# A change to a kernel

A Trainium2 kernel in raw Bass. Each change is traced through the code before it is run; then its result is given, and at the end why.

## The inputs

From the reference program:

~~~python
D_MODEL = 1024
BATCH = 1
SEQ = 512
DEPTH = 2
DEC_BATCH = 1
DEC_SEQ = 32
PAST_LEN = 512
CHUNK = 64
N_RET_HEADS = 4
RET_DK = 128
RET_DV = 256
RET_ROPE_THETA = 10000.0
N_DIFF_HEADS = 8
DIFF_HD = 64
DIFF_ROT = DIFF_HD // 4
ROPE_THETA = 500000.0
Q_BLOCK = 128
D_FF = 2816
CONV_W = 3
EPS = 1e-6
RET_QK = N_RET_HEADS * RET_DK
RET_V = N_RET_HEADS * RET_DV
DIFF_W = N_DIFF_HEADS * 2 * DIFF_HD
SPLITS = (RET_QK, RET_QK, RET_V, RET_V, DIFF_W, DIFF_W, DIFF_W, D_MODEL, D_MODEL)
IN_W = sum(SPLITS)
kernel_name = 'hybrid_retention_diffattn_streaming_step'
_drawn_inputs = setup_inputs
def setup_inputs(seed: int = 0) -> dict:
    key = jax.random.key(seed)
    ks = jax.random.split(key, 24)
    def nrm(k, shape, scale):
        return jax.random.normal(k, shape, jnp.float32) * scale
    return {
        'x_prompt': nrm(ks[0], (BATCH, SEQ, D_MODEL), 1.0),
        'x_sample': nrm(ks[1], (DEC_BATCH, DEC_SEQ, D_MODEL), 1.0),
        'cache_k': nrm(ks[2], (DEPTH, DEC_BATCH, PAST_LEN, N_DIFF_HEADS, 2 * DIFF_HD), 1.0),
        'cache_v': nrm(ks[3], (DEPTH, DEC_BATCH, PAST_LEN, N_DIFF_HEADS, 2 * DIFF_HD), 1.0),
        'state_ret': nrm(ks[4], (DEPTH, DEC_BATCH, N_RET_HEADS, RET_DK, RET_DV), 0.5),
        'state_conv': nrm(ks[5], (DEPTH, DEC_BATCH, CONV_W - 1, 2 * D_FF), 1.0),
        'norm1_g': 1.0 + nrm(ks[6], (DEPTH, D_MODEL), 0.05),
        'w_in': nrm(ks[7], (DEPTH, D_MODEL, IN_W), D_MODEL ** -0.5),
        'ret_norm_g': 1.0 + nrm(ks[8], (DEPTH, RET_DV), 0.05),
        'q_norm_g': 1.0 + nrm(ks[9], (DEPTH, DIFF_HD), 0.05),
        'k_norm_g': 1.0 + nrm(ks[10], (DEPTH, DIFF_HD), 0.05),
        'lambda_q1': nrm(ks[11], (DEPTH, DIFF_HD), 0.1),
        'lambda_k1': nrm(ks[12], (DEPTH, DIFF_HD), 0.1),
        'lambda_q2': nrm(ks[13], (DEPTH, DIFF_HD), 0.1),
        'lambda_k2': nrm(ks[14], (DEPTH, DIFF_HD), 0.1),
        'diff_norm_g': 1.0 + nrm(ks[15], (DEPTH, 2 * DIFF_HD), 0.05),
        'w_branch_a': nrm(ks[16], (DEPTH, RET_V, D_MODEL), RET_V ** -0.5),
        'w_branch_b': nrm(ks[17], (DEPTH, DIFF_W, D_MODEL), DIFF_W ** -0.5),
        'w_out': nrm(ks[18], (DEPTH, D_MODEL, D_MODEL), D_MODEL ** -0.5),
        'norm2_g': 1.0 + nrm(ks[19], (DEPTH, D_MODEL), 0.05),
        'w_up': nrm(ks[20], (DEPTH, D_MODEL, 2 * D_FF), D_MODEL ** -0.5),
        'conv_w': nrm(ks[21], (DEPTH, CONV_W, 2 * D_FF), CONV_W ** -0.5),
        'conv_b': nrm(ks[22], (DEPTH, 2 * D_FF), 0.02),
        'w_down': nrm(ks[23], (DEPTH, D_FF, D_MODEL), D_FF ** -0.5),
    }
def setup_inputs(seed=0):
    import zlib
    import numpy as np
    out = dict(_drawn_inputs(seed))
    spreads = {}
    factors = {'conv_b': 2.787}
    for name, (base, spread) in spreads.items():
        noise = np.random.default_rng([zlib.crc32(name.encode()), seed]).standard_normal(out[name].shape)
        drawn = base * np.exp(spread * noise) if base else spread * noise
        out[name] = __import__('jax').numpy.asarray(drawn.astype(out[name].dtype))
    for name, factor in factors.items():
        out[name] = (out[name] * factor).astype(out[name].dtype)
    return out
~~~

## The kernel

This version passes the check below. Parts that the changes do not touch are left out, as marked.

~~~python
from contextlib import ExitStack, contextmanager
import numpy as np
import concourse.bass as bass
from concourse import mybir
F32 = mybir.dt.float32
F32R = mybir.dt.float32r
ALU = mybir.AluOpType
ACT = mybir.ActivationFunctionType
AX = mybir.AxisListType.X
ds = bass.ds
P = 128
DEPTH = 2
D_MODEL = 1024
SEQ = 512
DEC = 32
PAST = 512
TOK = SEQ + DEC
HALF = TOK // 2
NT = SEQ // P
TILES = NT + 1
# ... lines 21 to 27 left out
KC = D_MODEL // P
UC = 256
# ... lines 30 to 32 left out
FB = FT // 2
# ... lines 34 to 62 left out
        np.eye(P, dtype=f), rc.reshape(P, -1), rs.reshape(P, -1), dc.reshape(P, -1), dsn.reshape(P, -1),
# ... lines 64 to 86 left out
        self.phase = "P"
# ... lines 88 to 95 left out
        self.layer, self.phase, self.index, self.here, self.waited = None, "end", None, {}, {}
# ... lines 97 to 99 left out
        self.phase, self.here, self.last, self.waited = phase, {}, None, {}
# ... lines 101 to 116 left out
    def at(self, sem, key=None, k=None):
        if k is None:
            k = self.known.keys[(self.phase, sem, key)] if self.known else 1
        k = max(k, self.waited.get(sem, k))
        if sem in self.pending and k > self.waited[sem]:
            self.settle()
        self.waited[sem] = k
        self.pending.add(sem)
        if self.known is None:
            return self.handles(sem), 1
        c = self.known
        if self.phase == "P":
            return self.handles(sem), k
        value = c.per.get("P", {}).get(sem, 0) + k
        if self.phase == "end":
            return self.handles(sem), value + DEPTH * c.layer(sem)
        value += c.start(self.phase).get(sem, 0)
        if c.layer(sem):
            value = self.layer * c.layer(sem) + value
        each = c.per.get(self.phase, {}).get(sem, 0)
        if self.index is not None and each:
            value = self.index * each + value
        return self.handles(sem), value
    def own(self):
        sem, k = self.last or (self.step, self.here.get(self.step, 0))
        return self.at(sem, k=k)
    def up(self, sem, key=None, n=1):
        self.pending.clear()
        self.here[sem] = self.here.get(sem, 0) + n
        if key is not None:
            assert (self.phase, sem, key) not in self.seen.keys, (self.phase, sem, key)
            self.seen.keys[(self.phase, sem, key)] = self.here[sem]
        if n == 1:
            self.last = (sem, self.here[sem])
        return self.handles(sem), n
# ... lines 152 to 159 left out
def program(nc, A, known):
# ... lines 161 to 163 left out
    with ctx:
# ... lines 165 to 171 left out
        acc = sb("acc", [P, TOK])
# ... lines 173 to 182 left out
        hl1 = sb("hl1", [P, KC, 2, TOK], F32R)
        xs = sb("xs", [P, KC, 2, DEC], F32R)
# ... lines 185 to 189 left out
        at = 0
# ... lines 191 to 213 left out
        rstd = sb("rstd", [P, 60])
        ssr = sb("ssr", [P, TILES, RET_HEADS])
        rest = sb("rest", [DEC, UC])
# ... lines 217 to 222 left out
        rawq = sb("rawq", [P, TILES, UC], F32, base)
        rk = rawq
        with ExitStack() as s:
            qz = sb("qz", [P, 2, 2 * TOK], F32, s)
            kdT = sb("kdT", [P, 2, TOK], F32, s)
            vd = sb("vd", [P, TILES, UC], F32, s)
            rawk = sb("rawk", [P, TILES, UC], F32, s)
# ... lines 230 to 238 left out
            sums = sb("sums", [P, 2, 2], F32, s)
# ... lines 240 to 250 left out
        with ExitStack() as s:
# ... lines 252 to 254 left out
            hl2 = sb("hl2", [P, KC, 2, TOK], F32R, s)
# ... lines 256 to 258 left out
            up = sb("up", [P, 2, 2, GP + 2], F32, s)
# ... lines 260 to 264 left out
        ps = ctx.enter_context(nc.psum_tensor("ps", [P, 4096], F32))
# ... lines 266 to 272 stand in the diff
            return ps[0:rows, BANK[bank] + off:BANK[bank] + off + n]
        UNITS = dict(S=1, D=4, R=11, M=16, F=FB + KC, G=FB + KC)
        FIRST = dict(S=0, D=1, R=17, M=28, F=44, G=55)
        LEN = dict(S=[UNIT], D=[UNIT] * 4, R=[UNIT] * 11, M=[UNIT] * 16, F=[UNIT] * FB + [DU] * KC, G=[UNIT] * FB + [DU] * KC)
# ... lines 277 to 290 left out
        def column(l, v):
            return vecs[:, ds(l, 1), v:v + 1].rearrange("p a b -> p (a b)")
        NORM2, RET_G, NEXT_NORM1 = KC, 2 * KC, 2 * KC + 3
        CUT = [(c, None) for c in range(KC - 1)] + [(KC - 1, 0), (KC - 1, 1)]
# ... lines 295 to 305 left out
        def sync_program(S):
# ... lines 307 to 368 left out
            e.wait_ge(*S.at("kv_out", k=0))
# ... lines 370 to 372 left out
            e.wait_ge(*S.at("w_ready", k=0))
        def pool_program(S):
            e = S.e
            def lo(phase, j):
                n = prep_len(phase, j)
                s = slot(phase, j)
# ... lines 379 to 384 stand in the diff
                e.tensor_tensor(rstd[:, at:at + n], ms[:, at:at + n], mhalf[:, at:at + n], ALU.pow).then_inc(
                    *S.up("pool_step", ("rstd", key)))
            def norm_power(bank):
                e.wait_ge(*S.at(f"dve_free_{bank}", "mean"))
                e.tensor_tensor(rs1[:, :], ms5[:, :], mhalf[:, 0:TILES], ALU.pow).then_inc(*S.up("rs_ready", "rstd"))
            S.prime("w_ready", 2)
            S.prime("pool_step", 1)
            e.memset(mhalf[:, :], -0.5).then_inc(*S.up("pool_step"))
            e.memset(one[:, :], 1.0).then_inc(*S.up("pool_step", "one"))
            lo("P", 0)
            with S.layers() as l:
                with S.body("S"):
# ... lines 397 to 399 left out
                    e.memset(rawq[:, NT, :], 0.0).then_inc(*S.up("pool_step", "zeroed"))
                    e.memset(rawk[:, NT, :], 0.0).then_inc(*S.up("pool_step"))
                    e.memset(odif[:, NT, :], 0.0).then_inc(*S.up("pool_step"))
                    e.memset(nmax[:, :, :], 0.0).then_inc(*S.up("pool_step"))
                    e.wait_ge(*S.own())
                    S.settle()
                    e.memset(qz[DIFF_HD:P, :, 0:TOK], 0.0).then_inc(*S.up("pool_step"))
                    e.wait_ge(*S.own())
# ... lines 408 to 414 stand in the diff
                    lo("D", 2)
                    power(20, "k")
                    lo("D", 3)
                    lo("D", 4)
                with S.body("R"):
                    for j in range(1, UNITS["R"] + 1):
                        lo("R", j)
                        if j % 3 == 2:
                            h = j // 3
                            e.wait_ge(*S.at("dve_step", ("ms", "ret", h)))
                            e.tensor_tensor(rsr[:, :], msr[:, :], mhalf[:, 0:TILES], ALU.pow).then_inc(*S.up("pool_step", ("rstd", "ret", h)))
# ... lines 426 to 440 left out
        def pe_program(S):
# ... lines 442 to 455 left out
            def mm_bank():
                tile[0] += 1
                return f"mm{(tile[0] - 1) % 2}"
# ... lines 459 to 464 left out
            def t_tile(j, col, half, X, act=0, dve=0, bank=None, chunk=None, last=None):
# ... lines 466 to 469 left out
                for c in range(KC):
                    w0 = c * UC + col * P
                    hi, lo = (X[:, c, v, half * HALF:(half + 1) * HALF] for v in (0, 1))
                    wh, wl = whi[:, s, w0:w0 + P], wlo[:, s, w0:w0 + P]
                    if chunk:
                        chunk(c, half)
                    e.matmul(out, wh, hi, start=(c == 0), stop=False)
                    e.matmul(out, wh, lo, start=False, stop=False)
                    ins = e.matmul(out, wl, hi, start=False, stop=(c == KC - 1))
                keys = [("T", j, col, half)] + ([("end", j)] if (col and half if last is None else last) else [])
# ... lines 480 to 486 stand in the diff
                ins.then_inc(*S.up("st_ready", "stats"))
            def spread(bank, other):
                acquire(other)
                acquire(bank, dve=1)
                e.wait_ge(*S.at("rs_ready", "rstd" if S.phase == "F" else None, None if S.phase == "F" else 0))
                for m in range(TILES):
                    r = ROWS[m]
# ... lines 494 to 501 stand in the diff
                    for c in range(KC):
                        hi, lo = (X[:, c, v, m * P:(m + 1) * P] for v in (0, 1))
                        wh, wl = (w[:, slot(S.phase, j), c * UC:(c + 1) * UC] for w in (whi, wlo))
                        if chunk:
                            chunk(c, int(m > 1))
                        e.matmul(out, hi, wh, start=(c == 0), stop=False)
                        e.matmul(out, hi, wl, start=False, stop=False)
                        ins = e.matmul(out, lo, wh, start=False, stop=(c == KC - 1))
                    ready(ins, ("N", j, m))
                else:
                    out = pv(bank, 2 * DEC, UC)
                    for c in range(KC):
                        st = XS[:, c, :, :].rearrange("p v s -> p (v s)")
# ... lines 515 to 527 stand in the diff
                        after(m)
# ... lines 529 to 535 left out
            S.prime("o_ready", 1)
            S.prime("t_ready", 1)
            S.prime("s_ready", 1)
            e.wait_ge(*S.at("pool_step", "one"))
# ... lines 540 to 549 stand in the diff
                            out = pv(S_BANKS[m], P, UC)
                            hi, lo = (hl1[:, c, v, m * P:(m + 1) * P] for v in (0, 1))
                            wh, wl = (w[:, 0, c * UC:(c + 1) * UC] for w in (whi, wlo))
                            e.matmul(out, hi, wh, start=(c == 0), stop=False)
                            e.matmul(out, hi, wl, start=False, stop=False)
# ... lines 555 to 560 stand in the diff
                        st = xs[:, c, :, :].rearrange("p v s -> p (v s)")
# ... lines 562 to 572 stand in the diff
                        for c in range(NT):
                            ins = e.transpose(pv("t", P, P, c * P), kc_n[:, c, :], ident)
                        ins.then_inc(*S.up("t_ready", ("kc", hh)))
                    def queries(m):
                        if m == 1:
                            e.wait_ge(*S.at("tables", k=0))
# ... lines 579 to 585 stand in the diff
                        for kind, t, c in FILL[filled[0]:filled[0] + n]:
                            u = 2 if kind == "g" else 3
                            if (t, c) == (0, 0) and kind != "s":
                                e.wait_ge(*S.at("w_ready", k=u))
# ... lines 590 to 593 left out
                            if kind == "g":
                                out = pv(bank, P, HALF)
                                w0 = c * UC + (t // 2) * P
                                hi, lo = (hl1[:, c, v, (t % 2) * HALF:(t % 2 + 1) * HALF] for v in (0, 1))
# ... lines 598 to 602 left out
                            elif kind == "q":
                                out = pv(bank, P, UC)
                                hi, lo = (hl1[:, c, v, t * P:(t + 1) * P] for v in (0, 1))
# ... lines 606 to 649 left out
                    def weighted(n):
# ... lines 651 to 657 left out
                        else:
# ... lines 659 to 663 left out
                            ins.then_inc(*S.up("t_ready", ("a", n)))
                    def values(n):
                        hh, ib = steps[n]
                        acquire("o", act=1)
# ... lines 668 to 688 stand in the diff
                            scores(n + 2)
                        fill(FILL_SHARE[n])
# ... lines 691 to 761 left out
                with S.body("M"):
                    start()
                    tile[0] = 0
                    def t_unit(j, X, act=0, dve=0, before=None, chunk=None):
                        e.wait_ge(*S.at("w_ready", k=j))
                        for t in range(4):
                            if before:
                                before(t)
                            t_tile(j, t // 2, t % 2, X, act, dve, bank=M_BANKS[t], chunk=chunk)
                    def ret_chunk(c):
                        if c == 0:
                            e.wait_ge(*S.at("act_step", k=0))
                        feature_transposes(lambda m: oret[0:ROWS[m], c, m, :], f"s{c % 2}", ("ret", c), 1, 1)
# ... lines 775 to 788 stand in the diff
                        if c == KC - 2:
                            e.wait_ge(*S.at("dve_free_s0", ("lo", "dif", KC - 2)))
                        if c == KC - 1:
                            e.wait_ge(*S.at("dve_free_s1", ("lo", "dif", KC - 1)))
                    for u in range(4):
                        t_unit(8 + u, hl1, dve=1, chunk=dif_ready if u == 0 else None)
                    def merged(c, half):
                        if c == 0:
                            e.wait_ge(*S.at("dve_step", ("lo", "mer", 10, 3)))
# ... lines 798 to 801 left out
                def feed_forward(phase):
                    start()
                    for j in range(FB):
                        e.wait_ge(*S.at("w_ready", k=j))
                        for t in range(4):
                            t_tile(j, 1 - t // 2, t % 2, hl1, dve=1 + t % 2, bank=UP_BANKS[j % 2][t], last=(t == 3),
                                   chunk=half_ready if phase == "F" and j == 0 and t < 2 else None)
# ... lines 809 to 818 left out
                    def down(u, half, k0, k1):
# ... lines 820 to 825 left out
                        for k in range(k0, k1):
                            wh, wl = (w[:, s, k * P:(k + 1) * P] for w in (whi, wlo))
                            hi, lo = (act[:, k, v, a:a + width] for v in (0, 1))
# ... lines 829 to 848 left out
                with S.body("G"):
                    feed_forward("G")
        SOFF = [0, 512, 896, 1152]
# ... lines 852 to 863 stand in the diff
            e = S.e
            def hi(phase, j, part):
                n = prep_len(phase, j)
                s = slot(phase, j)
                if part == 0:
                    if phase != "P":
                        if j >= 2:
                            e.wait_ge(*S.at("mm_ready", ("end", j - 2)))
                        else:
                            e.wait_ge(*S.at("mm_ready", k=0))
                    if phase != "P":
                        e.wait_ge(*S.at(f"raw{s}", k=32 * (j // 2 + 1)))
                if phase == "P":
                    e.wait_ge(*S.at(f"first{part}", "in"))
                a, b = (0, n // 2) if part == 0 else (n // 2, n)
                e.activation(whi[:, s, a:b], raw[:, s, a:b], ACT.Copy).then_inc(*S.up("hi_ready", ("hi", j, part)))
# ... lines 880 to 889 left out
            def norm_hi(c, part, g):
                h = span(part)
                S.settle()
                e.activation(hl1[:, c, 0, h], x[:, c, h], ACT.Copy, scale=g).then_inc(*S.up("h_hi", ("hi", c, part)))
            def norm_square(c, part):
                h = span(part)
                if c == 0:
                    e.wait_ge(*S.at("st_ready", k=0))
                if c > 2:
                    e.wait_ge(*S.at("acc_ready", ("acc", c - 2)))
                e.activation(acc[:, h] if c == 0 else sq[:, c % 2, h], x[:, c, h], ACT.Square).then_inc(
                    *S.up("sq_ready", ("sq", c, part)))
            def norm_chunk(c, part, g):
                norm_hi(c, part, g)
                norm_square(c, part)
# ... lines 905 to 921 left out
            e.wait_ge(*S.at("pool_step", "one"))
            e.activation(hr[:, 0:1], one[:, :], ACT.Square).then_inc(*S.up("act_step"))
            e.wait_ge(*S.at("gains", "in"))
# ... lines 925 to 934 stand in the diff
            e.activation(aT[:, 0, 0:2 * DEPTH], aT[:, 0, 8:8 + 2 * DEPTH], ACT.Exp).then_inc(*S.up("act_step", key="lexp"))
            with S.layers() as l:
# ... lines 937 to 942 stand in the diff
                        e.activation(rawq[:, m, :], pv(S_BANKS[m], P, UC), ACT.Copy, scale=rs1[:, m:m + 1]).then_inc(
                            *S.up(f"act_free_{S_BANKS[m]}", ("q", m)))
                    rest_copy(S_BANKS[NT], ("N", 0, NT), None)
                with S.body("D") as p:
                    def square(buf, name):
                        e.wait_ge(*S.own())
                        e.activation(prob[:, :, :].rearrange("p a b -> p (a b)")[:, 0:TILES * UC],
                                     buf[:, :, :].rearrange("p a b -> p (a b)"), ACT.Square).then_inc(
                                         *S.up("act_step", key=("sq", name)))
# ... lines 952 to 964 stand in the diff
                            if m < NT:
                                e.wait_ge(*S.at("mm_ready", ("N", u, m)))
                                e.activation(buf[:, m, :], pv(bank, P, UC), ACT.Copy, scale=rs1[:, m:m + 1]).then_inc(
                                    *S.up(f"act_free_{bank}", (name, m)))
# ... lines 969 to 976 stand in the diff
                                e.wait_ge(*S.at("pool_step", k=0))
# ... lines 978 to 983 left out
                    e.wait_ge(*S.at("t_ready", ("kc", 0)))
                    e.activation(kcT[:, :], pv("t", P, PAST), ACT.Copy).then_inc(*S.up("act_free_t", ("kc", 0)))
                    cache_load(S, e, l, p, 1, "k")
# ... lines 987 to 993 stand in the diff
                                e.activation(mer[:, ds(p * 2 + tt // 2, 1), (tt % 2) * HALF:(tt % 2 + 1) * HALF].rearrange("p a b -> p (a b)"),
                                             pv(bank, P, HALF), ACT.Copy).then_inc(*S.up(f"act_free_{bank}", ("ga", tt)))
                                if tt == 3:
# ... lines 997 to 1003 stand in the diff
                                e.activation(rawq[:, tt, :], pv(bank, P, UC), ACT.Copy, scale=rs1[:, tt:tt + 1]).then_inc(
                                    *S.up(f"act_free_{bank}", ("q'", tt)))
                            else:
                                rest_copy("mm0", ("N", 3, NT), prev)
# ... lines 1008 to 1057 left out
                    exps(0)
# ... lines 1059 to 1065 stand in the diff
                        if n == 6:
                            e.wait_ge(*S.at("t_ready", ("kc", 1)))
# ... lines 1068 to 1229 left out
                def feed_forward(phase):
# ... lines 1231 to 1288 left out
                    hi(phase, FB + 1, 1)
# ... lines 1290 to 1296 stand in the diff
                        if phase == "G":
                            next_norm(u - 1, None)
                        if u == 2:
                            e.wait_ge(*S.at("dve_free_o", "cs"))
# ... lines 1301 to 1323 left out
        def dve_program(S):
# ... lines 1325 to 1329 left out
            def norm_mean(bank):
                e.wait_ge(*S.at("st_ready", "stats"))
                e.wait_ge(*S.own())
                e.tensor_scalar(ms5[:, 0:NT], pv(bank, P, NT), 1.0 / D_MODEL, EPS, ALU.mult, ALU.add).then_inc(
                    *S.up(f"dve_free_{bank}"))
                e.tensor_scalar(ms5[0:2 * DEC, NT:TILES], pv(bank, 2 * DEC, 1, NT), 1.0 / D_MODEL, EPS, ALU.mult, ALU.add).then_inc(
                    *S.up(f"dve_free_{bank}", "mean"))
# ... lines 1337 to 1341 left out
            def norm_lo(c, part, g):
# ... lines 1343 to 1345 left out
                e.scalar_tensor_tensor(out=hl1[:, c, 1, h], in0=x[:, c, h], scalar=g, in1=hl1[:, c, 0, h].bitcast(F32),
                                       op0=ALU.mult, op1=ALU.subtract).then_inc(*S.up("h_lo", ("lo", c, part)))
            def norm_sum(c, part):
# ... lines 1349 to 1361 stand in the diff
            for b in BANK:
# ... lines 1363 to 1366 left out
            e.memset(ssr[:, :, :], 1.0).then_inc(*S.up("dve_step", key="ones"))
# ... lines 1368 to 1376 stand in the diff
                e.wait_ge(*S.own())
                e.tensor_tensor(v[:, 0:2, :], v[:, 0:2, :], v[:, 2:4, :], ALU.mult).then_inc(*S.up("dve_step"))
# ... lines 1379 to 1389 left out
                e.tensor_tensor(lam[:, l:l + 1], lam[:, l:l + 1], lamc[:, l:l + 1], ALU.subtract).then_inc(*S.up("dve_step"))
# ... lines 1391 to 1393 left out
                e.tensor_copy(sgn[DEC:2 * DEC, l:l + 1], lam[0:DEC, l:l + 1]).then_inc(*S.up("dve_step"))
            for l in range(DEPTH):
                e.wait_ge(*S.own())
                e.tensor_tensor(gd[:, l:l + 1], vecs[:, l, 18:19], lamc[:, 2 + l:3 + l], ALU.mult).then_inc(*S.up("dve_step"))
            with S.layers() as l:
                def sample_sum(buf, bank, key, *name):
                    e.wait_ge(*S.at(f"act_free_{bank}", ("rest",) + key))
                    e.wait_ge(*S.own())
# ... lines 1402 to 1408 stand in the diff
                    sample_sum(rawq[0:DEC, NT, :], S_BANKS[NT], ("N", 0, NT), "q")
                with S.body("D") as p:
                    lreg = l
                    e.wait_ge(*S.at("pool_step", k=0))
# ... lines 1413 to 1418 left out
                    def qk_apply(buf, name, v, between=None):
                        e.wait_ge(*S.at("pool_step", ("rstd", name)))
                        b3 = buf[:, :, :].rearrange("p m (h d) -> p (m h) d", d=DIFF_HD)
                        e.wait_ge(*S.own())
                        e.tensor_tensor(b3, b3, rstd[:, 0:20].unsqueeze(2).broadcast_to([P, 20, DIFF_HD]), ALU.mult).then_inc(
                            *S.up("dve_step"))
                        e.wait_ge(*S.own())
                        e.tensor_tensor(b3, b3, qkg[:, ds(lreg, 1), v, :].broadcast_to([P, 20, DIFF_HD]), ALU.mult).then_inc(
                            *S.up("dve_step"))
                        if between:
                            between()
                        b4 = buf[:, :, :].rearrange("p m (h d) -> p m h d", d=DIFF_HD)
                        x1, x2 = b4[:, :, :, 0:8], b4[:, :, :, 8:16]
                        c, s = (t.unsqueeze(2).broadcast_to([P, TILES, 4, 8]) for t in (dcos, dsin))
                        t1, t2 = (rt[:, k, :].rearrange("p (m h d) -> p m h d", m=TILES, h=4) for k in (0, 1))
                        e.wait_ge(*S.own())
                        e.tensor_tensor(t1, x2, s, ALU.mult).then_inc(*S.up("dve_step"))
                        e.wait_ge(*S.own())
                        e.tensor_tensor(t2, x1, s, ALU.mult).then_inc(*S.up("dve_step"))
                        e.wait_ge(*S.own())
                        e.tensor_tensor(x1, x1, c, ALU.mult).then_inc(*S.up("dve_step"))
                        e.wait_ge(*S.own())
                        e.tensor_tensor(x2, x2, c, ALU.mult).then_inc(*S.up("dve_step"))
                        e.wait_ge(*S.own())
                        e.tensor_tensor(x1, x1, t1, ALU.subtract).then_inc(*S.up("dve_step"))
# ... lines 1444 to 1451 stand in the diff
# ... lines 1452 to 1455 left out
# ... lines 1456 to 1462 stand in the diff
                        b = n % 2
# ... lines 1464 to 1527 left out
                with S.body("R"):
                    for hh in range(RET_HEADS):
# ... lines 1530 to 1547 left out
                        e.tensor_tensor(t1, x2, s, ALU.mult).then_inc(*S.up("dve_step"))
                        e.wait_ge(*S.own())
                        e.tensor_tensor(t2, x1, s, ALU.mult).then_inc(*S.up("dve_step"))
                        e.wait_ge(*S.own())
                        e.tensor_tensor(x1, x1, c, ALU.mult).then_inc(*S.up("dve_step"))
                        e.wait_ge(*S.own())
                        e.tensor_tensor(x2, x2, c, ALU.mult).then_inc(*S.up("dve_step"))
                        e.wait_ge(*S.own())
                        e.tensor_tensor(x1, x1, t1, ALU.subtract).then_inc(*S.up("dve_step"))
                        e.wait_ge(*S.own())
                        e.tensor_tensor(x2, x2, t2, ALU.add).then_inc(*S.up("dve_step", key=("rope", hh)))
# ... lines 1559 to 1602 left out
                        e.tensor_tensor(sTs_x[:, :], pv("s0", DEC, DEC), decay[0:DEC, hh % 2, 0:DEC], ALU.mult).then_inc(
                            *S.up("dve_free_s0", ("sTs", hh)))
# ... lines 1605 to 1627 left out
                        e.tensor_scalar(msr[:, :], ssr[:, :, head], 1.0 / RET_DV, EPS,
                                        ALU.mult, ALU.add).then_inc(*S.up("dve_step", key=("ms", "ret", hh)))
                        e.wait_ge(*S.at("pool_step", ("rstd", "ret", hh)))
                        e.tensor_tensor(rsr[:, :], rsr[:, :], rs1[:, :], ALU.mult).then_inc(*S.up("dve_step", key=("rsr", hh)))
                with S.body("M"):
                    e.wait_ge(*S.at("act_free_o", k=0))
                    e.wait_ge(*S.at("act_free_t", k=0))
                    def sums_of_dif(q):
                        e.wait_ge(*S.at("act_step", ("sqd", q)))
                        e.wait_ge(*S.own())
# ... lines 1638 to 1646 stand in the diff
                            e.wait_ge(*S.own())
                            e.tensor_tensor(v, v, rs, ALU.mult).then_inc(
                                *S.up("dve_step", key=("odif", q) if m == NT else None))
# ... lines 1650 to 1679 left out
                    for j in (2, 3):
                        for t in range(4):
                            ret_lo(4 * (j - 2) + t)
# ... lines 1683 to 1690 stand in the diff
                            bank = M_BANKS[t]
                            c, h0 = 2 * u + t // 2, (t % 2) * HALF
                            if t % 2:
                                e.wait_ge(*S.at(f"act_free_s{c % 2}", ("dif", c)))
                                e.wait_ge(*S.own())
                                e.scalar_tensor_tensor(out=hl1[:, c, 1, :], in0=pv(f"s{c % 2}", P, TOK), scalar=gd[:, ds(l, 1)],
                                                       in1=hl1[:, c, 0, :].bitcast(F32), op0=ALU.mult, op1=ALU.subtract).then_inc(
# ... lines 1698 to 1701 left out
                            e.wait_ge(*S.own())
# ... lines 1703 to 1710 stand in the diff
                            bank = M_BANKS[t]
# ... lines 1712 to 1724 left out
                            e.scalar_tensor_tensor(out=hl2[:, c, 1, h0:h0 + HALF], in0=mer[:, c, h0:h0 + HALF], scalar=0.5, in1=hl2[:, c, 0, h0:h0 + HALF].bitcast(F32), op0=ALU.mult, op1=ALU.subtract).then_inc(
                                *S.up("dve_step", key=("lo", "mer", j, t)))
                    for n in range(2 * KC):
                        u, t = n // 4, n % 4
                        v = x[:, n // 2, (n % 2) * HALF:(n % 2 + 1) * HALF]
# ... lines 1730 to 1736 stand in the diff
                        k = f * FB + j + s * FT
                        return conv[:, ds(l, 1), v, k:k + 1]
                    def evict(j, s, half):
                        bank = UP_BANKS[j % 2][2 * (1 - s) + half]
                        e.wait_ge(*S.at("mm_ready", ("T", j, s, half)))
# ... lines 1742 to 1799 left out
                    for n in range(2 * KC):
# ... lines 1801 to 1806 left out
                        else:
                            v = x[:, c, HALF:SEQ]
                            e.tensor_tensor(v, v, pv(bank, P, SEQ - HALF), ALU.add).then_inc(*S.up(f"dve_free_{bank}"))
# ... lines 1810 to 1816 stand in the diff
                            e.wait_ge(*S.own())
                            e.tensor_copy(csT[:, :, :].rearrange("p a b -> p (a b)"), pv("o", 2 * FB, 4 * P)).then_inc(
                                *S.up("dve_free_o", "cs"))
# ... lines 1820 to 1905 left out
~~~

## The check

Each version is built for the chip and then run in the instruction-level simulator with its race detector on. The run must end, and the outputs must be finite and agree with the reference within bounds. A version can fail by a data race, a semaphore race, a deadlock, NaN or inf, wrong values, a read of memory that it has not written, or a refusal by the build. The simulator fills memory that was never written with NaN and refuses most reads of bytes that still belong to an earlier tile. The race detector takes semaphore waits and drains, with what follows from them, as order. Queue order serves between TensorE's matmuls and transposes, except in the row-tile case below; on another engine it does not order a compute instruction's write after an earlier compute instruction's read, whatever the distance. It also counts as data races, when nothing orders them, two engines on one PSUM bank and 32-partition quadrant, reads included; two matmuls from different row tiles of one tiling mode into one bank and quadrant; and two Pool instructions in which different Q7 cores both read or both write the same 16 partitions, the cores being counted from each operand's start partition. A wait on an engine's compute instruction covers its earlier compute instructions. Most reads of SBUF or PSUM bytes last written under another tensor's name are refused, padding included.

## Change 1, to the kernel above

~~~diff
--- before.py
+++ after.py
@@ -266,7 +266,7 @@
         BANK = dict(mm0=0, mm1=512, s0=1024, s0b=1536, s1=2048, s1b=2560, t=3072, o=3584)
         UP_BANKS = (("s0", "s1", "s0b", "s1b"), ("mm0", "mm1", "t", "o"))
         M_BANKS = ("mm0", "mm1", "t", "o")
-        S_BANKS = ("t", "o", "s0", "s1", "s0b")
+        S_BANKS = ("o", "s0", "s1", "s0b", "s1b")
         def down_bank(n):
             return ("mm0", "mm1", "t")[(n + 2) % 3]
         def pv(bank, rows, n, off=0):
@@ -379,6 +379,8 @@
                 for part, (a, b) in enumerate(((0, n // 2), (n // 2, n))):
                     e.wait_ge(*S.at("hi_ready", ("hi", j, part) if phase == "P" else None, None if phase == "P" else 2 * j - 1 + part))
                     ins = e.tensor_tensor(wlo[:, s, a:b], raw[:, s, a:b], whi[:, s, a:b].bitcast(F32), ALU.subtract)
+                    if part == 0 and (phase, j) in (("P", 0), ("G", UNITS["G"])):
+                        ins.then_inc(*S.up("w_half"))
                 ins.then_inc(*S.up("w_ready", ("lo", j)))
             def power(n, key, at=0):
                 e.wait_ge(*S.at("dve_step", ("ms", key)))
@@ -408,7 +410,7 @@
                     S.settle()
                     e.memset(qz[0:DIFF_HD, :, TOK:2 * TOK], 0.0).then_inc(*S.up("pool_step"))
                     lo("S", 1)
-                    norm_power("s1b")
+                    norm_power("t")
                 with S.body("D") as p:
                     lo("D", 1)
                     power(20, "q")
@@ -480,7 +482,10 @@
                 ready(ins, *keys)
             def stats(bank):
                 acquire(bank, dve=2)
-                e.wait_ge(*S.at("acc_ready", k=0))
+                if S.phase == "S":
+                    e.wait_ge(*S.at("acc_ready", ("acc", KC - 1)))
+                else:
+                    e.wait_ge(*S.at("acc_ready", k=0))
                 blocks = [(m, m * P, (m + 1) * P) for m in range(NT)] + [(NT, SEQ - DEC, TOK), (NT, SEQ, TOK)]
                 for m, a, b in blocks:
                     ins = e.matmul(pv(bank, b - a, 1, m), acc[:, a:b], one[:, :], start=True, stop=True)
@@ -494,8 +499,8 @@
                     ins = e.matmul(pv(bank, P, r, m * P), rs1[0:r, m:m + 1].broadcast_to([r, P]), ident[0:r, 0:r],
                                    start=True, stop=True)
                 ins.then_inc(*S.up("s_ready", "spread"))
-            def n_tile(j, m, X, XS, act=0, dve=0, chunk=None):
-                bank = mm_bank()
+            def n_tile(j, m, X, XS, act=0, dve=0, chunk=None, bank=None):
+                bank = bank or mm_bank()
                 acquire(bank, act, dve)
                 if m < NT:
                     out = pv(bank, P, UC)
@@ -515,13 +520,13 @@
                         e.matmul(out, st, whi[:, slot(S.phase, j), c * UC:(c + 1) * UC], start=(c == 0), stop=False)
                         ins = e.matmul(out, st, wlo[:, slot(S.phase, j), c * UC:(c + 1) * UC], start=False, stop=(c == KC - 1))
                     ready(ins, ("N", j, m), ("end", j))
-            def n_unit(j, X, XS, dve=False, before=None, after=None, chunk=None):
+            def n_unit(j, X, XS, dve=False, before=None, after=None, chunk=None, last_bank=None):
                 e.wait_ge(*S.at("w_ready", k=j))
                 for m in range(TILES):
                     if before:
                         before(m)
                     if m == NT:
-                        n_tile(j, m, X, XS, act=1, dve=1)
+                        n_tile(j, m, X, XS, act=1, dve=1, bank=last_bank)
                     else:
                         n_tile(j, m, X, XS, act=int(not dve), dve=int(dve), chunk=chunk if m in (0, 2) else None)
                     if after:
@@ -540,10 +545,12 @@
             with S.layers():
                 with S.body("S"):
                     start()
-                    e.wait_ge(*S.at("w_ready", k=0))
+                    e.wait_ge(*S.at("w_half", k=0))
                     for m in range(TILES):
                         acquire(S_BANKS[m], act=1, dve=int(m == NT))
                     for c in range(KC):
+                        if c == KC // 2:
+                            e.wait_ge(*S.at("w_ready", k=0))
                         for m in range(NT):
                             if m in (0, 2):
                                 half_ready(c, m // 2)
@@ -555,6 +562,8 @@
                             ins = e.matmul(out, lo, wh, start=False, stop=(c == KC - 1))
                             if c == KC - 1:
                                 ready(ins, ("N", 0, m))
+                        if c == KC - 2:
+                            stats("t")
                     e.wait_ge(*S.at("xs_ready", k=0))
                     out = pv(S_BANKS[NT], 2 * DEC, UC)
                     for c in range(KC):
@@ -562,11 +571,10 @@
                         e.matmul(out, st, whi[:, 0, c * UC:(c + 1) * UC], start=(c == 0), stop=False)
                         ins = e.matmul(out, st, wlo[:, 0, c * UC:(c + 1) * UC], start=False, stop=(c == KC - 1))
                     ready(ins, ("N", 0, NT), ("end", 0))
-                    stats("s1b")
                 with S.body("D"):
                     start()
                     tile[0] = 0
-                    n_unit(0, hl1, xs)
+                    n_unit(0, hl1, xs, last_bank="o")
                     def cached_keys(hh):
                         e.wait_ge(*S.at(f"cache_k{hh}", "in"))
                         acquire("t", act=1)
@@ -579,7 +587,7 @@
                             e.wait_ge(*S.at("dve_step", ("rope", "q")))
                             for hh in range(2):
                                 feature_transposes(lambda m: rawq[0:ROWS[m], m, hh * P:(hh + 1) * P], f"s{hh}", ("q", hh), 1, 2)
-                    n_unit(1, hl1, xs, after=queries)
+                    n_unit(1, hl1, xs, after=queries, last_bank="o")
                     cached_keys(0)
                     filled = [0, None]
                     def fill(n):
@@ -668,21 +676,23 @@
                         if ib < NT:
                             e.wait_ge(*S.at("act_free_t", ("aT", n)))
                             if n == 0:
-                                e.wait_ge(*S.at("act_free_mm0", ("v", 3)))
-                                e.wait_ge(*S.at("act_free_mm1", ("v", 2)))
+                                e.wait_ge(*S.at("act_free_mm1", ("v", 3)))
+                                e.wait_ge(*S.at("act_free_mm0", ("v", 2)))
                             for jb in range(ib + 1):
                                 ins = e.matmul(pv("o", P, HW), aT[:, n % 2, jb * P:(jb + 1) * P],
                                                vd[:, jb, hh * HW:(hh + 1) * HW], start=(jb == 0), stop=(jb == ib))
                         else:
                             e.wait_ge(*S.at("dve_free_t", ("aT", n)))
-                            e.wait_ge(*S.at("dve_free_mm1", ("rest", "v")))
+                            e.wait_ge(*S.at("dve_free_o", ("rest", "v")))
                             e.wait_ge(*S.at(f"cache_v{hh}", "in"))
                             for c in range(TILES):
                                 r = ROWS[c]
                                 v = vc_n[:, c, :] if c < NT else vd[0:DEC, NT, hh * HW:(hh + 1) * HW]
                                 ins = e.matmul(pv("o", DEC, HW), aTs[0:r, c, :], v, start=(c == 0), stop=(c == NT))
                         ins.then_inc(*S.up("o_ready", (hh, ib)))
+                    fill(FILL_MID)
                     scores(0)
+                    fill(FILL_MID)
                     scores(1)
                     for n in range(10):
                         if n + 2 < 10:
@@ -775,14 +785,20 @@
                     spread("s0", "s0b")
                     for j in range(4):
                         t_unit(j, hl1, dve=1, before=(lambda t, j=j: ret_chunk(4 * (j - 2) + t)) if j >= 2 else None)
-                    e.wait_ge(*S.at("dve_free_s0", ("lo", "ret", KC - 2)))
-                    e.wait_ge(*S.at("dve_free_s1", ("lo", "ret", KC - 1)))
+                    def ret_ready(c, half):
+                        if c == 0:
+                            e.wait_ge(*S.at("dve_free_s1", ("lo", "ret", KC - 3)))
+                        if c == KC - 2:
+                            e.wait_ge(*S.at("dve_free_s0", ("lo", "ret", KC - 2)))
+                        if c == KC - 1:
+                            e.wait_ge(*S.at("dve_free_s1", ("lo", "ret", KC - 1)))
                     def dif_chunk(c):
                         if c in (0, 4):
                             e.wait_ge(*S.at("dve_step", ("odif", c // 4)))
                         feature_transposes(lambda m: odif[0:ROWS[m], m, c * P:(c + 1) * P], f"s{c % 2}", ("dif", c), 1, 1)
                     for u in range(4):
-                        t_unit(4 + u, hl2, dve=1, before=lambda t, u=u: dif_chunk(2 * u + t // 2) if t % 2 else None)
+                        t_unit(4 + u, hl2, dve=1, before=lambda t, u=u: dif_chunk(2 * u + t // 2) if t % 2 else None,
+                               chunk=ret_ready if u == 0 else None)
                     def dif_ready(c, half):
                         if c == 0:
                             e.wait_ge(*S.at("dve_free_s1", ("lo", "dif", KC - 3)))
@@ -852,12 +868,13 @@
         FILL = ([("g", t, c) for t in range(4) for c in range(KC)] + [("q", t, c) for t in range(NT) for c in range(KC)]
                 + [("s", 0, c) for c in range(KC)])
         FILL_FIRST = 16
-        FILL_SHARE = (5, 5, 5, 5, 5, 5, 5, 5, 5, 5)
+        FILL_MID = 2
+        FILL_SHARE = (5, 5, 5, 4, 4, 5, 5, 5, 4, 4)
         FILL_DONE = {}
         for end in range(KC, len(FILL) + 1, KC):
             kind, t, _ = FILL[end - 1]
             FILL_DONE[(kind, t)] = ([-1] if end <= FILL_FIRST else []) + [
-                n for n in range(10) if FILL_FIRST + sum(FILL_SHARE[:n + 1]) >= end] + [10]
+                n for n in range(10) if FILL_FIRST + 2 * FILL_MID + sum(FILL_SHARE[:n + 1]) >= end] + [10]
         def filled_at(n):
             return [tile for tile, at in FILL_DONE.items() if at[0] == n]
         def act_program(S):
@@ -925,10 +942,8 @@
             for c, part in CUT:
                 e.wait_ge(*S.at(f"x_in{c}", "x"))
                 norm_hi(c, part, vecs[:, 0, c:c + 1])
-                if c in (2, 4):
-                    hi("P", 0, c // 2 - 1)
-            for c, part in CUT:
-                norm_square(c, part)
+                if c in (1, 3):
+                    hi("P", 0, c // 2)
             sample_copies()
             e.wait_ge(*S.at("params", "in"))
             e.wait_ge(*S.at("dve_step", "lamp"))
@@ -937,6 +952,9 @@
                 with S.body("S"):
                     hi("S", 1, 0)
                     hi("S", 1, 1)
+                    for c, part in CUT:
+                        e.wait_ge(*S.at("h_lo", k=0 if part else c - KC))
+                        norm_square(c, part)
                     e.wait_ge(*S.at("rs_ready", "rstd"))
                     for m in range(NT):
                         e.wait_ge(*S.at("mm_ready", ("N", 0, m)))
@@ -952,13 +970,10 @@
                     for s in ("dve_step", "dve_free_o", "kv_out", "o_ready", "t_ready", "dve_free_mm0", "dve_free_s0b",
                               "act_free_mm0", "act_free_mm1", "act_free_t", "act_free_o", "act_free_s0", "act_free_s1"):
                         e.wait_ge(*S.at(s, k=0))
-                    square(rawq, "q")
                     prev = None
-                    t = 0
                     for u, (name, buf) in enumerate((("k", rawk), ("v", vd))):
                         for m in range(TILES):
-                            bank = f"mm{t % 2}"
-                            t += 1
+                            bank = f"mm{m % 2}" if m < NT else "o"
                             if m == 0:
                                 hi("D", u + 1, 0)
                                 hi("D", u + 1, 1)
@@ -969,8 +984,10 @@
                             else:
                                 rest_copy(bank, ("N", u, m), prev)
                                 prev = (f"dve_free_{bank}", ("rest", name))
+                            if u == 0 and m == 0:
+                                square(rawq, "q")
                             if u == 1 and m == 0:
-                                e.wait_ge(*S.at("dve_free_mm0", ("rest", "k")))
+                                e.wait_ge(*S.at("dve_free_o", ("rest", "k")))
                                 e.wait_ge(*S.at("dve_step", ("ss", "q")))
                                 square(rawk, "k")
                             if u == 1 and m == 2:
@@ -987,7 +1004,7 @@
                     def take_filled(n):
                         for kind, tt in filled_at(n):
                             if kind == "g":
-                                bank = f"mm{(10 + tt) % 2}"
+                                bank = f"mm{tt % 2}"
                                 e.wait_ge(*S.at("mm_ready", ("T", 2, tt // 2, tt % 2)))
                                 e.wait_ge(*S.own())
                                 S.settle()
@@ -997,7 +1014,7 @@
                                     hi("D", 4, 0)
                                     hi("D", 4, 1)
                             elif kind == "q":
-                                bank = f"mm{(14 + tt) % 2}"
+                                bank = f"mm{tt % 2}"
                                 e.wait_ge(*S.at("mm_ready", ("N", 3, tt)))
                                 if tt == 0:
                                     e.wait_ge(*S.at("s_ready", ("q", 1)))
@@ -1059,7 +1076,7 @@
                     e.wait_ge(*S.at("dve_step", ("rope", "k")))
                     kv_store(S, e, l, p, "k", rawk)
                     exps(1)
-                    e.wait_ge(*S.at("dve_free_mm1", ("rest", "v")))
+                    e.wait_ge(*S.at("dve_free_o", ("rest", "v")))
                     e.wait_ge(*S.own())
                     kv_store(S, e, l, p, "v", vd)
                     for n in range(10):
@@ -1290,7 +1307,7 @@
                     def next_norm(c, part):
                         n = 2 * c + (1 if part is None else part)
                         e.wait_ge(*S.at(f"dve_free_{down_bank(n)}", ("x", n)))
-                        norm_chunk(c, part, column(l, NEXT_NORM1 + c))
+                        norm_hi(c, part, column(l, NEXT_NORM1 + c))
                     for u in range(1, KC):
                         hi(phase, FB + u + 1, 0)
                         hi(phase, FB + u + 1, 1)
@@ -1349,13 +1366,14 @@
                 e.wait_ge(*S.at("sq_ready", ("sq", c, part)))
                 e.wait_ge(*S.own())
                 e.tensor_tensor(acc[:, :], acc[:, :], sq[:, c % 2, :], ALU.add).then_inc(*S.up("acc_ready", ("acc", c)))
-            def norm_behind(n, g):
+            def norm_behind(n, g, sums):
                 if n == 2 * KC - 1:
                     norm_lo(KC - 1, 1, g(KC - 1))
-                    norm_sum(KC - 1, 1)
+                    if sums:
+                        norm_sum(KC - 1, 1)
                 elif n >= 2 and n % 2 == 0:
                     norm_lo(n // 2 - 1, None, g(n // 2 - 1))
-                    if n > 2:
+                    if n > 2 and sums:
                         norm_sum(n // 2 - 1, None)
                     if n == 2 * KC - 2:
                         norm_lo(KC - 1, 0, g(KC - 1))
@@ -1368,9 +1386,6 @@
             e.wait_ge(*S.at("gains", "in"))
             for c, part in CUT:
                 norm_lo(c, part, vecs[:, 0, c:c + 1])
-            for c, part in CUT:
-                if c and part != 0:
-                    norm_sum(c, part)
             e.wait_ge(*S.at("lambdas", "in"))
             for l in range(DEPTH):
                 v = prob[:, l, 0:4 * DIFF_HD].rearrange("p (a b) -> p a b", a=4)
@@ -1402,7 +1417,10 @@
                     e.scalar_tensor_tensor(out=buf, in0=pv(bank, DEC, UC), scalar=rs1[0:DEC, NT:TILES], in1=rest[:, 0:UC],
                                            op0=ALU.mult, op1=ALU.add).then_inc(*S.up(f"dve_free_{bank}", ("rest",) + name))
                 with S.body("S"):
-                    norm_mean("s1b")
+                    for c, part in CUT:
+                        if c and part != 0:
+                            norm_sum(c, part)
+                    norm_mean("t")
                     e.wait_ge(*S.at("rs_ready", "rstd"))
                     e.tensor_scalar(hr[:, :], rs1[:, :], 0.5, None, ALU.mult).then_inc(*S.up("dve_step"))
                     e.wait_ge(*S.at("pool_step", "zeroed"))
@@ -1444,8 +1462,7 @@
                         e.wait_ge(*S.own())
                         e.tensor_tensor(x2, x2, t2, ALU.add).then_inc(*S.up("dve_step", key=("rope", name)))
                     qk_sums("q")
-                    qk_apply(rawq, "q", 0)
-                    sample_sum(rawk[0:DEC, NT, :], "mm0", ("N", 0, 4), "k")
+                    qk_apply(rawq, "q", 0, lambda: sample_sum(rawk[0:DEC, NT, :], "o", ("N", 0, 4), "k"))
                     qk_sums("k")
                     for hh in range(2):
                         e.wait_ge(*S.at("s_ready", ("q", hh)))
@@ -1456,7 +1473,7 @@
                         e.tensor_scalar(qz[DIFF_HD:P, hh, TOK:TOK + DEC], ps[DIFF_HD:P, BANK[f"s{hh}"] + SEQ:BANK[f"s{hh}"] + TOK], DIFF_HD ** -0.5, None, ALU.mult).then_inc(
                             *S.up(f"dve_free_s{hh}", key=("q1", hh)))
                     qk_apply(rawk, "k", 1)
-                    sample_sum(vd[0:DEC, NT, :], "mm1", ("N", 1, 4), "v")
+                    sample_sum(vd[0:DEC, NT, :], "o", ("N", 1, 4), "v")
                     steps = [(hh, ib) for hh in range(2) for ib in range(TILES)]
                     def maxes(n):
                         hh, ib = steps[n]
@@ -1638,9 +1655,10 @@
                         e.tensor_reduce(ss[:, q * 20:q * 20 + 20], squares_of_dif[:, :, :].rearrange("p m (h d) -> p (m h) d", h=4), AX, ALU.add).then_inc(
                             *S.up("dve_step", key=("ssd", q)))
                         mean(20, HW, f"dif{q}", q * 20)
-                    def scale_dif(q):
-                        e.wait_ge(*S.at("pool_step", ("rstd", f"dif{q}")))
-                        for m in range(TILES):
+                    def scale_dif(q, m0, m1):
+                        if m0 == 0:
+                            e.wait_ge(*S.at("pool_step", ("rstd", f"dif{q}")))
+                        for m in range(m0, m1):
                             r = ROWS[m]
                             v = odif[0:r, m, q * 512:(q + 1) * 512].rearrange("p (h d) -> p h d", h=4)
                             rs = rstd[0:r, q * 20 + m * 4:q * 20 + m * 4 + 4].unsqueeze(2).broadcast_to([r, 4, HW])
@@ -1683,8 +1701,12 @@
                             raw_gate(j, t)
                             if t % 2:
                                 kept_gate(2 * j + t // 2)
-                            if j == 3 and t == 0:
-                                scale_dif(0)
+                            if j == 2:
+                                scale_dif(0, t, t + 1)
+                            elif t == 0:
+                                scale_dif(0, NT, TILES)
+                            else:
+                                scale_dif(1, t - 1, t)
                     for u in range(4):
                         j = 4 + u
                         for t in range(4):
@@ -1703,8 +1725,8 @@
                             e.scalar_tensor_tensor(out=mer[:, c, h0:h0 + HALF], in0=mer[:, c, h0:h0 + HALF], scalar=1.0,
                                                    in1=pv(bank, P, HALF), op0=ALU.add, op1=ALU.mult).then_inc(
                                 *S.up(f"dve_free_{bank}", ("wa", u, t)))
-                            if u == 0 and t == 3:
-                                scale_dif(1)
+                            if u == 0 and t in (1, 3):
+                                scale_dif(1, 3 + t // 2, 4 + t // 2)
                     for u in range(4):
                         j = 8 + u
                         for t in range(4):
@@ -1730,7 +1752,7 @@
                         e.wait_ge(*S.at("mm_ready", ("T", 12 + u, t // 2, t % 2)))
                         e.wait_ge(*S.own())
                         e.tensor_tensor(v, v, pv(M_BANKS[t], P, HALF), ALU.add).then_inc(*S.up(f"dve_free_{M_BANKS[t]}", ("x", u, t)))
-                        norm_behind(n, lambda c: column(l, NORM2 + c))
+                        norm_behind(n, lambda c: column(l, NORM2 + c), True)
                 def feed_forward(phase):
                     f = GROUP[phase]
                     def w(v, j, s):
@@ -1810,7 +1832,7 @@
                             v = x[:, c, SEQ:TOK]
                             e.tensor_tensor(v, v, pv(bank, P, DEC, SEQ + 2 - HALF), ALU.add).then_inc(*S.up(f"dve_free_{bank}", ("x", n)))
                         if phase == "G":
-                            norm_behind(n, lambda c: column(l, NEXT_NORM1 + c))
+                            norm_behind(n, lambda c: column(l, NEXT_NORM1 + c), False)
                         if n == 2:
                             e.wait_ge(*S.at("o_ready", "cs"))
                             e.wait_ge(*S.at("cs_out", k=0))
~~~

### Trace

1. The diff in order.
 - `S_BANKS` becomes o, s0, s1, s0b, s1b. The sample tile (m=4) moves from s0b to s1b.
 - `lo` gains a `w_half` increment. `norm_power` reads the mean under t.
 - `stats` in phase S waits for `("acc", KC - 1)` and is issued at c=6 into bank t.
 - `n_tile` and `n_unit` take a bank. In D the sample tiles of units 0 and 1 go to o.
 - `FILL_MID`, `FILL_SHARE` and the written expressions for the mm banks of the fills change.
 - In M, `ret_ready` replaces two waits.
 - ACT squares move from P and G into S, behind `h_lo` waits. `square(rawq, "q")` moves behind tile m=0 of unit k.
 - On DVE the sums move into S, `sample_sum` for k moves into `qk_apply`, and `scale_dif` is split by m.

2. Does `w_half` cover what PE reads early? A unit has 8·256 = 2048 columns, so part 0 is columns 0 to 1023, which are chunks c=0..3. Each `wlo` write follows the matching `hi_ready`, so `whi` is covered too. PE takes `w_half` before c=0 and `w_ready` at `c == KC // 2` = 4. The count is 1 from P for layer 0, and 2 after one increment in G for layer 1. This matches the last chunk of each half.

3. The `h_lo` waits use k = c-8. `CUT` has nine entries, so each norm gives nine increments. In layer 0, c=0 waits for 9-8 = 1, c=6 for 7, (7,0) for 9-1 = 8, and (7,1) for 9. In layer 1 the per-layer total is added. DVE alone raises the semaphore in the printed lines, so no other increment can fill the count.

4. Can S deadlock around `stats`? PE stops after chunk 6 for `("acc", 7)`. That sum needs ACT's squares, which need `h_lo` from P or G, `st_ready` at the start of S, and `acc_ready` of c-2. None of these needs a PE instruction of this S. In S, `acc` is overwritten only after `st_ready` k=0, so the earlier stats reads are done. The stats' bank t is separate from the five accumulating banks, so their accumulation bits are untouched; the Trainium skill's PSUM page limits a `first_mm` clear to the bank written. No cycle is found.

5. D bank numbering. Unit 0 uses mm0, mm1, mm0, mm1, o, and unit 1 the same. ACT reads `mm{m % 2}` and "o". Eight mm tiles have been taken, so g tiles start at mm0, as do the q tiles after four more; the last "s" tile is number 16, mm0. ACT's `rest_copy("mm0", ("N", 3, NT), prev)` agrees. `values(0)` now waits for `("v", 3)` on mm1 and `("v", 2)` on mm0, which agree too.

6. Who orders the sample row of q? In S, ACT copies the rest from s1b, then DVE runs `sample_sum(rawq[0:DEC, NT, :], S_BANKS[NT], ("N", 0, NT), "q")`. That writes rawq rows 0..31, tile 4, reads `rest`, and increments `dve_free_s1b`. It is DVE's last instruction in S; the last `dve_step` of S is the earlier `hr` scaling.

7. ACT at the start of D waits at k=0 for "dve_step", "dve_free_o", "kv_out", "o_ready", "t_ready", "dve_free_mm0", "dve_free_s0b" and several `act_free` names. With the old `S_BANKS[NT]` = s0b, the wait on `dve_free_s0b` covered the q sample sum. That bank now gets no DVE free in S. `dve_free_s1b` is not in the list. `dve_step` k=0 reaches only `hr`, which precedes the sample sum.

8. Does the later position of `square` close it? Before it, ACT runs `hi("D", 1, 0)`, whose waits are `mm_ready` k=0 and `raw1`, then waits for `mm_ready` ("N", 0, 0) of D. That matmul uses mm0, hl1 and `w_ready`. Pool's chain to `w_ready` is `lo("S", 1)`, which needs `hi_ready`, and `norm_power("t")`, which needs `dve_free_t`. In the printed lines neither passes the q sample sum. PE's `start()` and `acquire` bodies are left out; the printed calls name only the bank being used, and s1b is not used there.

9. What does `square` touch? It reads `buf[:, :, :]` over `TILES * UC` columns, so rawq tile 4 is included. Its only wait is `S.own()`, which is ACT's own last increment. The first DVE instruction in D that ACT could wait on is itself behind the result, as `qk_sums("q")` consumes the square. So DVE's write of rawq[0:32, 4, :] and ACT's read have no order between them.

10. A second access of the same kind: `rest_copy` for k in unit 0 has `prev` = None and writes `rest`, while the q sample sum reads `rest`. It comes after `square` and shares the missing wait.

11. Does the sample sum of k inside `qk_apply` hang? DVE waits there for ACT's rest copy from o, fed by PE unit 0. ACT reaches that copy after `square(rawq)`. PE's `queries(1)`, which needs rope q, comes in unit 1 after unit 0 is done. ACT's later `square(rawk)` waits for `dve_free_o` ("rest", "k"), which DVE raises before rope q. The chain runs forward.

12. Fills: 16 + 2·2 + 46 = 66, and the old 16 + 50 = 66 as well, so the same remainder is left to the [10] entry. g tile 2 ends at 24, by n=0 at 25. Its bank mm0 held g tile 0, already taken at -1.

13. M: `ret_ready` at c=0 waits for s1 of chunk 5, and DVE order carries chunks 0..5; chunks 6 and 7 have their own waits. `scale_dif(0)` covers m=0..3 at j=2 and m=4 at j=3. `scale_dif(1)` covers m=0..2 at j=3 and m=3, 4 at u=0, t=1 and 3. The `odif` key stays on m=4, and PE needs q=1 only at chunk 4.

14. Weighing: layout, counts and wait cycles hold where printed. The sample row of q has lost the wait that ordered it, because the list still names s0b. DVE would probably finish first in time, so values may be right, but the race detector asks for order. The forecast is a data race on rawq (and `rest`) in layer 0, between DVE's sample sum and ACT's square. What could overturn it is a wait for all banks inside the unseen `start()`.

Verdict before the run: it fails with a data race (chance of passing: 22 in 100).

### Result

The version failed with a data race.

~~~text
RaceCondition: Single-core race (core 0)
READ(rawq) without proper synchronization with prior op WRITE(rawq) which is DVE instruction #37, but this READ is only synchronized with DVE instructions through #36.
Prior Instruction I-15717 : DVE TensorScalarPtr wait:S[dve_step]>=R[DVE_tmp_15714] out=[dt.float32@rawq_set+1024:[[1280, 32], [1, 256]]] in=[dt.float32@ps_set+2560:[[4096, 32], [1, 256]], dt.float32@rs1_set+4:[[5, 32], [1, 1]], dt.float32@rest_set:[[256, 32], [1, 256]]] op0=AluOpType.mult reverse0=False op1=AluOpType.add reverse1=False apply_transpose=False is_tensor_scalar_addr=False is_scalar_tensor_tensor=True is_tensor_tensor_scan=False negate_second_output=False  update:S[dve_free_s1b]++1
Current Instruction I-11110 : ACT Activation wait:S[act_free_mm0]>=R[Activation_tmp_11107] out=[dt.float32@prob_set:[[2048, 128], [1, 1280]]] in=[dt.float32@rawq_set:[[1280, 128], [1, 1280]], 0, 1, 0] func=ActivationFunctionType.Square  update:S[act_step]++1
~~~

## Trying a fix

Steps 6 to 9 found this fault. DVE instruction #37 is the q sample sum, with `update:S[dve_free_s1b]++1`; ACT's Square reads rawq synchronized only through #36. The stale name "dve_free_s0b" must become "dve_free_s1b", which also orders step 10's `rest`.

~~~diff
--- before.py
+++ after.py
@@ -968,5 +968,5 @@
                                      buf[:, :, :].rearrange("p a b -> p (a b)"), ACT.Square).then_inc(
                                          *S.up("act_step", key=("sq", name)))
-                    for s in ("dve_step", "dve_free_o", "kv_out", "o_ready", "t_ready", "dve_free_mm0", "dve_free_s0b",
+                    for s in ("dve_step", "dve_free_o", "kv_out", "o_ready", "t_ready", "dve_free_mm0", "dve_free_s1b",
                               "act_free_mm0", "act_free_mm1", "act_free_t", "act_free_o", "act_free_s0", "act_free_s1"):
                         e.wait_ge(*S.at(s, k=0))
~~~

The k=0 wait now counts the sample sum's own increment, DVE's last in S, so it covers every earlier DVE instruction, those behind the old s0b wait included. The sum needs only ACT work already issued in S, so no cycle arises. Later s1b increments follow the counted ones on DVE. What remains is a second fault hidden in `start()`, `acquire` or the moved squares; a pass is likelier. Chance of passing: 82 in 100.

The patched version passed the check.

The check found no further fault behind this one; the patched version was not run on a chip. The patch cures the fault. It also makes `hi("D", 1, 0)` and the first k copy wait for the sample sum, though neither touches rawq; a wait just before `square(rawq, "q")` is another place. "The sum needs only ACT work" is false: DVE also waits for `rs_ready` and Pool's "zeroed", neither of which needs ACT's part of this D. The try argues only for the first pass of D after S. D is repeated within a layer, as `with S.body("D") as p` and `ds(p * 2 + tt // 2, 1)` show; for the later passes part of DVE's lines is left out, and only the run bears out that the s0b wait can go there.

## Why change 1 failed

The rule that decides is that engines run in parallel and only semaphores order them, which the Trainium skill's architecture overview states. Before the change `S_BANKS[NT]` was "s0b", so the same list in D protected the read.

A chip has the same missing order: ACT could square the row while it still holds Pool's zeros (that memset is ordered before `square` through `lo("S", 1)`, `w_ready` and the first matmul of D). Whether timing would hide it is not known.

The trace in hindsight. The forecast was right, and steps 7 and 9 decided it. Step 8 has two slips that change nothing. S reads slot 0, so `hi("S", 1, 0)` likely fills slot 1 and `hi("D", 1, 0)` slot 0, which makes its wait `raw0` and not `raw1` (inferred, as `slot` is left out). `norm_power("t")` comes after `lo("S", 1)` on Pool, so it is not on the chain to the `w_ready` that D's first matmul takes.

Step 8 left the bodies of `start()` and `acquire` open; the message settles that they do not bring ACT the missing order. Step 10's second race on `rest` rests on the left-out body of `rest_copy` and is not named by the message, so it is only likely; in the patched version the s1b wait stands before that copy and covers it. The pass also settles, for the simulator, the doubts closed in steps 2 to 5 and 11 to 13.

To carry over. When a change moves a tile to another bank and semaphores are named after banks, check each hand-written wait list that names the old bank's semaphore, since it may be the only order for an SBUF buffer written by the same instruction.
